# A change to a kernel

A Trainium2 kernel in Tile. Each change is traced through the code before it is run; then its result is given, and at the end why.

## The inputs

From the reference program:

~~~python
D_MODEL = 1024
BATCH = 1
SEQ = 2048
DEPTH = 1
D_MIX = D_MODEL
HEAD_DIM = 64
RWKV_WIDTH = D_MIX // 2
SB_WIDTH = D_MIX - RWKV_WIDTH
RWKV_HEADS = RWKV_WIDTH // HEAD_DIM
SB_HEADS = SB_WIDTH // HEAD_DIM
DECAY_LORA = 64
ICLR_LORA = 64
SHIFT_COLS = 3 * RWKV_WIDTH + DECAY_LORA + ICLR_LORA
RWKV_COLS = SHIFT_COLS + RWKV_WIDTH
SB_COLS = 4 * SB_WIDTH
IN_COLS = RWKV_COLS + SB_COLS
Q_BLOCK = 128
NORM_EPS = 1e-6
GN_EPS = 64e-5
kernel_name = "hymba_rwkv7_stickbreaking_adaln"
_drawn_inputs = setup_inputs
def setup_inputs(seed: int = 0) -> dict:
    key = jax.random.key(seed)
    ks = jax.random.split(key, 20)
    nrm = lambda k, shape, s: s * jax.random.normal(k, shape, jnp.float32)
    return {
        "x": nrm(ks[0], (BATCH, SEQ, D_MODEL), 1.0),
        "c": nrm(ks[1], (BATCH, D_MODEL), 1.0),
        "norm_g": 1.0 + nrm(ks[2], (DEPTH, D_MODEL), 0.05),
        "ada_w": nrm(ks[3], (DEPTH, D_MODEL, 3 * D_MODEL), 0.5 * D_MODEL ** -0.5),
        "ada_b": nrm(ks[4], (DEPTH, 3 * D_MODEL), 0.02),
        "w_in": nrm(ks[5], (DEPTH, D_MODEL, IN_COLS), D_MODEL ** -0.5),
        "w_out": nrm(ks[6], (DEPTH, D_MIX, D_MODEL), D_MIX ** -0.5),
        "tshift_mu": jax.random.uniform(ks[7], (DEPTH, SHIFT_COLS), jnp.float32),
        "decay_w0": jax.random.uniform(ks[8], (DEPTH, RWKV_WIDTH), jnp.float32, minval=-4.0, maxval=1.0),
        "decay_w2": nrm(ks[9], (DEPTH, DECAY_LORA, RWKV_WIDTH), 0.5 * DECAY_LORA ** -0.5),
        "iclr_a0": nrm(ks[10], (DEPTH, RWKV_WIDTH), 0.5),
        "iclr_a2": nrm(ks[11], (DEPTH, ICLR_LORA, RWKV_WIDTH), 0.5 * ICLR_LORA ** -0.5),
        "k_k": 0.85 + nrm(ks[12], (DEPTH, RWKV_WIDTH), 0.05),
        "k_a": 1.0 + nrm(ks[13], (DEPTH, RWKV_WIDTH), 0.05),
        "r_k": nrm(ks[14], (DEPTH, RWKV_HEADS, HEAD_DIM), 0.1),
        "rwkv_ln_w": 1.0 + nrm(ks[15], (DEPTH, RWKV_WIDTH), 0.05),
        "rwkv_ln_b": nrm(ks[16], (DEPTH, RWKV_WIDTH), 0.02),
        "sb_norm_g": 1.0 + nrm(ks[17], (DEPTH, SB_WIDTH), 0.05),
        "final_g": 1.0 + nrm(ks[18], (D_MODEL,), 0.05),
    }
def setup_inputs(seed=0):
    import zlib
    import numpy as np
    out = dict(_drawn_inputs(seed))
    spreads = {}
    factors = {'norm_g': 2.99,
     'ada_b': 3.179,
     'decay_w2': 5.08,
     'k_k': 64.0,
     'k_a': 5.847,
     'rwkv_ln_w': 33.825,
     'rwkv_ln_b': 64.0,
     'sb_norm_g': 34.506}
    for name, (base, spread) in spreads.items():
        noise = np.random.default_rng([zlib.crc32(name.encode()), seed]).standard_normal(out[name].shape)
        drawn = base * np.exp(spread * noise) if base else spread * noise
        out[name] = __import__('jax').numpy.asarray(drawn.astype(out[name].dtype))
    for name, factor in factors.items():
        out[name] = (out[name] * factor).astype(out[name].dtype)
    return out
~~~

## The kernel

This version passes the check below. Parts that the changes do not touch are left out, as marked.

~~~python
import math
from contextlib import ExitStack, contextmanager, nullcontext
import concourse.bass as bass
from concourse import mybir
from concourse.masks import make_identity
F32 = mybir.dt.float32
F32R = mybir.dt.float32r
F16 = mybir.dt.float16
BF16 = mybir.dt.bfloat16
I32 = mybir.dt.int32
AF = mybir.ActivationFunctionType
ALU = mybir.AluOpType
AX = mybir.AxisListType
PSUM = bass.MemoryType.PSUM
DRAM = bass.MemoryType.DRAM
P = 128
D = 1024
KB = D // P
TB = 512
NEG_E = -math.exp(-0.5)
def _bc(ap, shape):
    return ap.to_broadcast(shape)
def _side(*jobs):
    jobs = [[g, 0.0, float(t)] for g, t in jobs]
    while jobs:
        j = min(jobs, key=lambda x: x[1] / x[2])
        try:
            c = next(j[0])
        except StopIteration:
            jobs.remove(j)
            continue
        j[1] += c
        yield c
def _prio(tc, gen, off):
    while True:
        with tc.high_priority(off):
            try:
                c = next(gen)
            except StopIteration:
                return
        yield c
def _merge(*jobs):
    _run(_side(*jobs))
def _run(gen):
    for _ in gen:
        pass
class _Slots:
    def __init__(self, nc, base, words, used, bufs):
        self.nc, self.base, self.words, self.used, self.bufs = nc, base, words, used, bufs
        self.rings, self.made = {}, {}
    def tile(self, shape, dtype, name, tag=None, bufs=None):
        tag = tag or name
        n = self.bufs if bufs is None else bufs
        ring = self.rings.setdefault(tag, [[], 0])
        size = math.prod(shape[1:]) * (2 if dtype in (F16, BF16) else 4)
        if len(ring[0]) < n:
            ring[0].append(self.used[0])
            self.used[0] += -(-size // 32) * 32
            assert self.used[0] <= 4 * self.words
        o = ring[0][ring[1] % n]
        ring[1] += 1
        key = (o, str(dtype), tuple(shape))
        if key not in self.made:
            self.made[key] = self.nc.alloc_sbuf_tensor_at(f"kept_{name}{o}", shape, dtype, offset=self.base + o)
        t = self.made[key]
        return t[tuple(slice(None) for _ in shape)]
def trunk(nc, a, out):
    import concourse.tile as tile
    ctx = ExitStack()
    PE, V, A, G, DMA = nc.tensor, nc.vector, nc.scalar, nc.gpsimd, nc.sync
    S = a["x"].shape[1]
    NB = S // TB
# ... lines 73 to 75 left out
    words = 23848
    ctx.enter_context(nc.sbuf_tensor("kept", [P, words], F32))
    used = [0]
    cp, hp, wp = (_Slots(nc, base, words, used, n) for n in (1, max(NB, 4), 5))
    def dram(name, shape):
        return nc.dram_tensor(name, shape, F32, kind="Internal").ap()
    stage = ExitStack()
    tc = stage.enter_context(tile.TileContext(nc, schedule_with_timeline_sim=True, name="attention"))
    sm = stage.enter_context(tc.tile_pool(name="small", bufs=2))
    pp = stage.enter_context(tc.tile_pool(name="ps", bufs=2, space=PSUM))
    NM = [2, 2, 2]
    def mm_ps(name="mm"):
        return pp.tile([P, TB], F32, tag="mm", bufs=NM[0], name=name)
    def z_ps(name="z"):
        return pp.tile([P, TB], F32, tag="z", bufs=NM[1], name=name)
    def tr_ps(name="tr"):
        return pp.tile([P, TB], F32, tag="tr", bufs=NM[2], name=name)
    def av_ps(name="av"):
        return pp.tile([P, TB], F32, tag="av", bufs=1, name=name)
    ident = cp.tile([P, P], F32, name="ident")
    make_identity(nc, ident)
    ones = cp.tile([P, P], F32, name="ones")
    G.memset(ones, 1.0)
    mhalf = cp.tile([P, 8], F32, name="mhalf")
    G.memset(mhalf, -0.5)
    id2 = cp.tile([P, 64], F32, name="id2")
    V.tensor_copy(out=id2[0:64], in_=ident[0:64, 0:64])
    V.tensor_copy(out=id2[64:128], in_=ident[64:128, 64:128])
    crow = cp.tile([8, P], F32, name="crow")
    DMA.dma_start(out=crow, in_=a["c"][0].rearrange("(r c) -> r c", c=P))
    vecs = [("ng", a["norm_g"], 0, 8), ("bsc", a["ada_b"], D, 8),
            ("bsh", a["ada_b"], 0, 8), ("mu", a["tshift_mu"], 0, 13), ("w0", a["decay_w0"], 0, 4),
# ... lines 108 to 111 left out
    cps = tr_ps("cps")
    PE.transpose(cps[:, 0:8], crow, ident[0:8, 0:8])
    cact = cp.tile([P, 8], F32, name="cact")
    A.activation(out=cact, in_=cps[:, 0:8], func=AF.Sigmoid)
    V.tensor_tensor(out=cact, in0=cact, in1=cps[:, 0:8], op=ALU.mult)
    rows = cp.tile([P, P], F32, name="rows")
    col = {}
    r0 = 0
    for i, (nm, ap, off, n) in enumerate(vecs):
        src = ap.rearrange("o h n -> o (h n)") if len(ap.shape) == 3 else ap
        A.dma_start(out=rows[r0:r0 + n], in_=src[0, off:off + n * P].rearrange("(r c) -> r c", c=P))
        col[nm] = r0
        r0 += n
    pv_ps = tr_ps()
    PE.transpose(pv_ps[:, 0:nrow], rows[0:nrow], ident[0:nrow, 0:nrow])
    pv = cp.tile([P, nrow], F32, name="pv")
    V.tensor_copy(out=pv, in_=pv_ps[:, 0:nrow])
    def vec(nm, n=1, o=0):
        return pv[:, col[nm] + o:col[nm] + o + n]
    w0h = cp.tile([P, 4], F32, name="w0h")
    V.tensor_scalar(out=w0h, in0=vec("w0", 4), scalar1=0.5, scalar2=None, op0=ALU.mult)
    a0h = cp.tile([P, 4], F32, name="a0h")
    V.tensor_scalar(out=a0h, in0=vec("a0", 4), scalar1=0.5, scalar2=None, op0=ALU.mult)
    kah = cp.tile([P, 4], F32, name="kah")
    V.tensor_scalar(out=kah, in0=vec("ka", 4), scalar1=0.5, scalar2=None, op0=ALU.mult)
    kam = cp.tile([P, 4], F32, name="kam")
    V.tensor_scalar(out=kam, in0=vec("ka", 4), scalar1=-0.5, scalar2=1.0, op0=ALU.mult, op1=ALU.add)
    nkk = cp.tile([P, 4], F32, name="nkk")
    V.tensor_scalar(out=nkk, in0=vec("kk", 4), scalar1=-1.0, scalar2=None, op0=ALU.mult)
    mu1 = cp.tile([P, 13], F32, name="mu1")
# ... lines 142 to 144 left out
    def load_x(b):
        xs = []
        for i in range(4):
            xt = xp_.tile([P, D], F32, tag="xa", name="xt")
            DMA.dma_start(out=xt, in_=x2[b * TB + i * P:b * TB + (i + 1) * P])
            xs.append(xt)
        xblk[b] = xs
    sbk = stage.enter_context(ExitStack())
    kp = sbk.enter_context(tc.tile_pool(name="kv", bufs=1))
    xctx = ExitStack()
    xp_ = xctx.enter_context(tc.tile_pool(name="xp", bufs=10))
    def ada_rows(e, k):
        ad = xp_.tile([P, D], F32, tag="xa", name="ad")
        DMA.dma_start(out=ad, in_=ada_w[k * P:(k + 1) * P, e * D:(e + 1) * D])
        return ad
    macc = [None, None]
    def mod_row(e, k):
        ad = ada_rows(e, k)
        if k == 0:
            V.tensor_scalar(out=macc[e], in0=ad, scalar1=cact[:, 0:1], scalar2=None, op0=ALU.mult)
        else:
            V.scalar_tensor_tensor(out=macc[e], in0=ad, scalar=cact[:, k:k + 1], in1=macc[e],
                                   op0=ALU.mult, op1=ALU.add)
    mod = tr_ps("mod")
    for e in range(2):
        mrow = [f("mrow") for f in ((z_ps, z_ps) if e == 0 else (mm_ps, mm_ps))]
        for k in range(KB):
            ad = ada_rows(e, k)
            for i in range(2):
                PE.matmul(mrow[i][0:1], cact[:, k:k + 1], ad[:, i * TB:(i + 1) * TB], start=k == 0, stop=k == KB - 1)
        if e == 0:
            load_x(0)
        modr = xp_.tile([P, D], F32, tag="macc", bufs=2, name="modr")
        for i in range(2):
            A.activation(out=modr[0:1, i * TB:(i + 1) * TB], in_=mrow[i][0:1], func=AF.Copy)
        for m in range(8):
            PE.matmul(mod[:, 8 * e + m:8 * e + m + 1], modr[0:1, m * P:(m + 1) * P], ones[0:1, 0:1],
                      start=True, stop=True)
    shift = cp.tile([P, 8], F32, name="shift")
    V.tensor_tensor(out=shift, in0=mod[:, 0:8], in1=vec("bsh", 8), op=ALU.add)
    gk = cp.tile([P, 8], F32, name="gk")
    V.tensor_tensor(out=gk, in0=mod[:, 8:16], in1=vec("bsc", 8), op=ALU.add)
    V.scalar_tensor_tensor(out=gk, in0=gk, scalar=1.0, in1=vec("ng", 8), op0=ALU.add, op1=ALU.mult)
    bnd = cp.tile([P, 8], F32, name="bnd")
    ash = cp.tile([P, 8], F32, name="ash")
# ... lines 190 to 193 left out
    hsc = cp.tile([P, 8], F32, name="hsc")
    V.tensor_scalar(out=hsc.bitcast(I32), in0=bnd.bitcast(I32), scalar1=0x7F800000, scalar2=None,
                    op0=ALU.bitwise_and)
    his = cp.tile([P, 8], F32, name="his")
    V.tensor_scalar(out=his, in0=hsc, scalar1=2.0 ** -14, scalar2=None, op0=ALU.mult)
    V.reciprocal(out=hsc, in_=his)
    gs = cp.tile([P, 8], F32, name="gs")
    V.tensor_tensor(out=gs, in0=gk, in1=hsc, op=ALU.mult)
    shs = cp.tile([P, 8], F32, name="shs")
    V.tensor_tensor(out=shs, in0=shift, in1=hsc, op=ALU.mult)
    hm = cp.tile([P, 2, 64], F32, name="hm")
# ... lines 205 to 207 left out
    hm2 = cp.tile([P, 2], F32, name="hm2")
    V.tensor_copy(out=hm2, in_=hm[:, :, 0])
    xmask = cp.tile([P, 1, 2, 64], F32, name="xmask")
    fmask = cp.tile([P, 1, 64], F32, name="fmask")
    pidx = xp_.tile([P, 64], I32, tag="pidx", bufs=1, name="pidx")
    cidx = xp_.tile([P, 64], I32, tag="cidx", bufs=1, name="cidx")
# ... lines 214 to 221 left out
    def make_h(b):
        xs = xblk[b]
        for xt in xs:
            st6 = sm.tile([P, 2, 6], F32, name="xst6")
            mv = sm.tile([P, 2], F32, name="xmv")
# ... lines 227 to 229 left out
            ss = sm.tile([P, 1], F32, name="ss")
# ... lines 231 to 233 left out
            rs = sm.tile([P, 1], F32, name="rs")
            G.tensor_tensor(out=rs, in0=ss, in1=mhalf[:, 0:1], op=ALU.pow)
            if b < 2:
                A.activation(out=xt, in_=xt, func=AF.Copy, scale=rs)
            else:
                G.tensor_tensor(out=xt, in0=xt, in1=_bc(rs, [P, D]), op=ALU.mult)
        hh = hp.tile([P, KB, TB], F16, tag="hth", name="hh")
        hl = hp.tile([P, KB, TB], F16, tag="htl", name="hl")
        for k in range(KB):
# ... lines 243 to 245 left out
            h32 = xp_.tile([P, TB], F32, tag="h32", bufs=3, name="h32")
# ... lines 247 to 252 left out
    W = {}
    SB0 = 2176
    WCOL = {"q": (SB0, None), "k": (SB0 + 512, None), "v": (SB0 + 1024, None), "g": (SB0 + 1536, None),
            "r": (1664, None), "z": (1536, 12), "rr": (0, 0), "rk": (512, 4), "rv": (1024, 8)}
    def w_load(kind, j, early=False):
        c0 = WCOL[kind][0] + j * P
        if early:
            raw = xp_.tile([P, D], F32, tag="xa", name="raw").rearrange("p (k c) -> p k c", k=KB)
        else:
            raw = wp.tile([P, KB, P], F32, tag="raw", bufs=1, name="raw")
        DMA.dma_start(out=raw, in_=w_in[:, c0:c0 + P].rearrange("(k p) c -> p k c", p=P))
        wm = sm.tile([P, KB], F32, name="wm")
        V.tensor_reduce(out=wm, in_=raw, axis=AX.X, op=ALU.max, apply_absolute_value=True)
        V.tensor_tensor(out=wm, in0=wm, in1=his, op=ALU.mult)
        m1 = sm.tile([P, 1], F32, name="m1")
        V.tensor_reduce(out=m1, in_=wm, axis=AX.X, op=ALU.max)
        W[kind, j] = (raw, m1)
    def w_split(kind, j):
        raw, m1 = W[kind, j]
        wh = wp.tile([P, KB, P], F16, tag="wh", name="wh")
        wl = wp.tile([P, KB, P], F16, tag="wl", name="wl")
        dg = wl.rearrange("p k c -> p (k c)")[:, 0:2 * P].bitcast(F32)
        A.activation(out=dg, in_=ident, func=AF.Copy, scale=m1)
        yield 0.3
        tp = tr_ps("wtp")
        PE.matmul(tp[:, 0:P], ones, dg, start=True, stop=True)
        yield 0.2
        mx = sm.tile([P, 1], F32, name="mx")
        V.tensor_reduce(out=mx, in_=tp[:, 0:P], axis=AX.X, op=ALU.max)
        V.tensor_scalar(out=mx, in0=mx, scalar1=1e-30, scalar2=None, op0=ALU.max)
        p2 = sm.tile([P, 1], F32, name="p2")
        V.tensor_scalar(out=p2.bitcast(I32), in0=mx.bitcast(I32), scalar1=0x7F800000, scalar2=None,
                        op0=ALU.bitwise_and)
        uns = wp.tile([P, 1], F32, tag="uns", bufs=8, name="uns")
        V.tensor_scalar(out=uns, in0=p2, scalar1=2.0 ** -14, scalar2=None, op0=ALU.mult)
        ws = sm.tile([P, 1], F32, name="ws")
        V.reciprocal(out=ws, in_=uns)
        rk = sm.tile([P, KB, 1], F32, name="rkw")
        V.tensor_scalar(out=rk[:, :, 0], in0=his, scalar1=ws, scalar2=None, op0=ALU.mult)
        (V if kind == "k" and j == 0 else G).tensor_tensor(out=raw, in0=raw, in1=_bc(rk, [P, KB, P]), op=ALU.mult)
        A.activation(out=wh, in_=raw, func=AF.Copy)
        V.tensor_tensor(out=wl, in0=raw, in1=wh, op=ALU.subtract)
        W[kind, j] = (wh, wl, uns)
        m = WCOL[kind][1]
        if m is not None:
            um = wp.tile([P, 1], F32, tag="um", bufs=8, name="um")
            u1 = wp.tile([P, 1], F32, tag="u1", bufs=8, name="u1")
            V.tensor_tensor(out=um, in0=uns, in1=vec("mu", 1, m + j), op=ALU.mult)
            V.tensor_tensor(out=u1, in0=uns, in1=mu1[:, m + j:m + j + 1], op=ALU.mult)
            W[kind, j] += (um, u1)
    def w_prep(kind, j):
        w_load(kind, j, True)
        _run(w_split(kind, j))
    order = []
    def pin(ins):
        order.append(ins.ins)
    def pinned():
        for p, i in zip(order, order[1:]):
            tc.add_manual_dep(i, p.name, mybir.DependencyInfo(mybir.DependencyClass.NoSync,
                                                              mybir.DependencyReason.DATA), reason="order")
        order.clear()
    def inproj(w, b, name):
        wh, wl = w[0], w[1]
        ps = mm_ps(name)
        for k in range(KB):
            pin(PE.matmul(ps, wh[:, k], hth[b][:, k], start=k == 0, stop=False))
            pin(PE.matmul(ps, wh[:, k], htl[b][:, k], start=False, stop=False))
            pin(PE.matmul(ps, wl[:, k], hth[b][:, k], start=False, stop=k == KB - 1))
            yield 0.65
        return ps
    def inproj_tok(w, b, name):
        wh, wl = w[0], w[1]
        ps = mm_ps(name)
        for i in range(4):
            t = slice(i * P, (i + 1) * P)
            for k in range(KB):
                pin(PE.matmul(ps[:, t], hth[b][:, k, t], wh[:, k], start=k == 0, stop=False))
                pin(PE.matmul(ps[:, t], hth[b][:, k, t], wl[:, k], start=False, stop=False))
                pin(PE.matmul(ps[:, t], htl[b][:, k, t], wh[:, k], start=False, stop=k == KB - 1))
                if k % 4 == 3:
                    yield 0.65
        return ps
    ydram = [[dram(f"y{m}_{b}", [P, TB]) for b in range(NB)] for m in range(8)]
    zero1 = cp.tile([P, 1], F32, name="zero1")
    G.memset(zero1, 0.0)
    def shifted(pool, w, b, mrow, carry, dst, tag="t2", bufs=2):
        ps = yield from inproj(w, b, "pss")
        t2 = pool.tile([P, TB + 1], F32, tag=tag, bufs=bufs, name="t2")
        um, u1 = w[3], w[4]
        A.activation(out=t2[:, 1:TB + 1], in_=ps, func=AF.Copy, scale=um)
        V.tensor_copy(out=t2[:, 0:1], in_=carry)
        nxt = sm.tile([P, 1], F32, tag=f"carry{mrow}", bufs=2, name="nxt")
        V.tensor_copy(out=nxt, in_=t2[:, TB:TB + 1])
        V.scalar_tensor_tensor(out=dst, in0=ps, scalar=u1, in1=t2[:, 0:TB], op0=ALU.mult, op1=ALU.add)
        return nxt
# ... lines 348 to 350 left out
    NST = 4 * NB
    kst, vst, qst = {}, {}, {}
    def proj_q(n):
        j, b = divmod(n, NB)
        wq = W["q", j]
        qt = kp.tile([P, 2, 2, TB], F32R, tag="qt", bufs=2, name="qt")
        ps = yield from inproj(wq, b, "psq")
        A.activation(out=qt[:, 0, 0], in_=ps, func=AF.Copy, scale=wq[2])
        V.scalar_tensor_tensor(out=qt[:, 0, 1], in0=ps, scalar=wq[2], in1=qt[:, 0, 0].bitcast(F32),
                               op0=ALU.mult, op1=ALU.subtract)
        DMA.dma_start(out=qt[64:128, 1].bitcast(F32), in_=qt[64:128, 0].bitcast(F32))
        DMA.dma_start(out=qt[0:64, 1].bitcast(F32), in_=qt[64:128, 0].bitcast(F32))
        DMA.dma_start(out=qt[64:128, 0].bitcast(F32), in_=qt[0:64, 0].bitcast(F32))
        qst[n] = qt
    def proj_k(n):
        j, b = divmod(n, NB)
        wk = W["k", j]
        kt = kp.tile([P, 2, TB], F32R, tag="kt", bufs=NB + 1, name="kt")
        ps = yield from inproj(wk, b, "psk")
        lo = kp.tile([P, TB], F32R, tag="klo", bufs=1, name="klo")
        A.activation(out=kt[:, 0], in_=ps, func=AF.Copy, scale=wk[2])
        V.scalar_tensor_tensor(out=lo, in0=ps, scalar=wk[2], in1=kt[:, 0].bitcast(F32),
                               op0=ALU.mult, op1=ALU.subtract)
        DMA.dma_start(out=kt[64:128, 1].bitcast(F32), in_=kt[64:128, 0].bitcast(F32))
        DMA.dma_start(out=kt[0:64, 1].bitcast(F32), in_=lo[64:128].bitcast(F32))
        DMA.dma_start(out=kt[64:128, 0].bitcast(F32), in_=lo[0:64].bitcast(F32))
        kst[n] = kt
    def proj_v(n):
        j, b = divmod(n, NB)
        wv = W["v", j]
        vt = kp.tile([P, 4, 2, 2, 64], F32R, tag="vt", bufs=NB + 1, name="vt")
        ps = (yield from inproj_tok(wv, b, "psv")).rearrange("p (t h d) -> p t h d", t=4, h=2)
        A.activation(out=vt[:, :, :, 0, :], in_=ps, func=AF.Copy, scale=wv[2])
        V.scalar_tensor_tensor(out=vt[:, :, :, 1, :], in0=ps, scalar=wv[2],
                               in1=vt[:, :, :, 0, :].bitcast(F32), op0=ALU.mult, op1=ALU.subtract)
        vst[n] = vt
    def proj_g(kind, j, b, pool):
        wg = W[kind, j]
        ps = yield from inproj(wg, b, "psg")
        sg = pool.tile([P, TB], F32, tag="sg", bufs=2, name="sg")
        A.activation(out=sg, in_=ps, func=AF.Sigmoid, scale=wg[2])
        V.scalar_tensor_tensor(out=sg, in0=ps, scalar=wg[2], in1=sg, op0=ALU.mult, op1=ALU.mult)
        DMA.dma_start(out=ydram[j if kind == "r" else 4 + j][b], in_=sg)
    first = []
    def combine(j, b, pool):
        if pool is None:
            both = wp.tile([P, 2, TB], F32, tag="raw", bufs=1, name="both")
            ol, sg = both[:, 0].rearrange("p (q c) -> p q c", q=4), both[:, 1]
        else:
            ol = pool.tile([P, 4, P], F32, tag="ol", bufs=1, name="ol")
            sg = pool.tile([P, TB], F32, tag="sgl", bufs=1, name="sgl")
        DMA.dma_start(out=ol, in_=bass.AP(tensor=odram.tensor, offset=odram.offset + b * TB * TB + j * P,
                                          ap=[[TB, P], [P * TB, 4], [1, P]]))
        DMA.dma_start(out=sg, in_=ydram[4 + j][b])
        for _ in range(1 if pool is None else 3):
            yield 0.8
        tp = tr_ps()
        with tc.issue_after(first[0]) if first else nullcontext():
            for q in range(4):
                PE.transpose(tp[:, q * P:(q + 1) * P], ol[:, q], ident)
        yield 0.45
        V.scalar_tensor_tensor(out=sg, in0=tp, scalar=vec("sbg", 1, j), in1=sg, op0=ALU.mult, op1=ALU.mult)
        DMA.dma_start(out=ydram[4 + j][b], in_=sg)
    NS, NU, LEAD, LAG = 11, 6, 7, 1
# ... lines 415 to 417 left out
    held = []
    def step(n):
        if n not in steps:
            b = n % NB
            steps[n] = ([(h, kb) for h in range(2) for kb in range(b, -1, -1)], {}, {}, {})
        return steps[n]
    def scores(n, i, sb):
        j, b = divmod(n, NB)
        groups, att, carry, _ = step(n)
        qt = qst[n]
# ... lines 428 to 430 left out
        diag = kb == b
        nk = (q + 1) * P if diag else TB
        qs = slice(q * P, (q + 1) * P)
        z = z_ps()
        pin(PE.matmul(z[:, 0:nk], qt[:, h, 0, qs], kt[:, h, 0:nk], start=True, stop=False))
        pin(PE.matmul(z[:, 0:nk], qt[:, h, 1, qs], kt[:, h, 0:nk], start=False, stop=True))
        u = sb.tile([P, TB + 1], F32, tag="u", bufs=NU, name="u")
        s = sb.tile([P, TB], F32, tag="s", bufs=NS, name="s")
# ... lines 439 to 442 left out
        if diag:
# ... lines 444 to 446 left out
            V.tensor_tensor_scan(out=ur, data0=ur, data1=mr, initial=u[:, nk:nk + 1], op0=ALU.mult, op1=ALU.max)
        else:
            G.tensor_copy(out=u[:, nk:nk + 1], in_=carry[h, q][:, 0:1])
            V.tensor_tensor_scan(out=ur, data0=ur, data1=mr, initial=u[:, nk:nk + 1], op0=ALU.mult, op1=ALU.bypass)
        G.tensor_tensor(out=s[:, 0:nk], in0=s[:, 0:nk], in1=u[:, 1:nk + 1], op=ALU.mult)
        carry[h, q] = u
        att[gi, q] = s
        return 0.45 * nk / TB
    def turn(n, i, sb):
        b = n % NB
# ... lines 457 to 463 left out
        ah = sb.tile([P, TB], F32R, tag="ah", bufs=LAG + 1, name="ah")
        al = sb.tile([P, TB], F32R, tag="al", bufs=LAG + 1, name="al")
# ... lines 466 to 468 left out
    def weigh(sb, n, i, ah, al, r):
# ... lines 470 to 480 left out
        if last:
            if h == 0:
                avs["o"] = sb.tile([P, TB], F32, tag="o2", bufs=1, name="o2")
            hs = slice(64 * h, 64 * h + 64)
            lo = sb.tile([P, TB], F32, tag="ot", bufs=1, name="olo")
# ... lines 486 to 489 left out
    def finish(n, o2, sb):
# ... lines 491 to 494 left out
        o8 = sb.tile([P, 8, 64], F32, tag="o2", bufs=1, name="otok")
        A.activation(out=o8.rearrange("p a d -> p (a d)"), in_=tp, func=AF.Copy)
        on = sb.tile([P, TB], F32, tag="ot", bufs=1, name="on").rearrange("p (t d) -> p t d", t=8)
        G.tensor_tensor(out=on, in0=o8, in1=o8, op=ALU.mult)
        ssq = sm.tile([P, 8, 1], F32, name="ssq")
        V.tensor_reduce(out=ssq[:, :, 0], in_=on, axis=AX.X, op=ALU.add)
        V.tensor_scalar(out=ssq, in0=ssq, scalar1=1.0 / 64, scalar2=1e-6, op0=ALU.mult, op1=ALU.add)
        rsq = sm.tile([P, 8, 1], F32, name="rsq")
        G.tensor_tensor(out=rsq[:, :, 0], in0=ssq[:, :, 0], in1=mhalf, op=ALU.pow)
        G.tensor_tensor(out=on, in0=o8, in1=_bc(rsq, [P, 8, 64]), op=ALU.mult)
        DMA.dma_start(out=bass.AP(tensor=odram.tensor, offset=odram.offset + 4 * b * TB + j * P,
                                  ap=[[4 * NB * TB, P], [TB, 4], [1, P]]),
                      in_=on.rearrange("p (t h) d -> p t (h d)", h=2))
    def attend(n, sb):
        p0 = seq.index((n, 0))
        p1 = p0 + 8 * (n % NB + 1)
# ... lines 511 to 513 left out
        for p in range(p0, p1):
# ... lines 515 to 520 left out
            if len(held) > LAG:
                weigh(sb, *held.pop(0))
            yield 0.43
        if n == NST - 1:
            while held:
                weigh(sb, *held.pop(0))
    def gate_row():
        macc.append(xp_.tile([P, D], F32, tag="macc", bufs=2, name="macc"))
        gr = xp_.tile([P, D], F32, tag="macc", bufs=2, name="gr")
        DMA.dma_start(out=gr[0:1], in_=a["ada_b"][:, 2 * D:3 * D])
        for k in range(KB):
            mod_row(2, k)
        for e in range(2):
            gps = mm_ps("gps")
            PE.matmul(gps[0:1], ones[:, 0:1], macc[2][:, e * TB:(e + 1) * TB], start=True, stop=True)
            V.tensor_tensor(out=gr[0:1, e * TB:(e + 1) * TB], in0=gps[0:1], in1=gr[0:1, e * TB:(e + 1) * TB],
                            op=ALU.add)
        DMA.dma_start(out=gdram.rearrange("(o k) c -> o (k c)", o=1), in_=gr[0:1])
    def proj_qkv(n):
        yield from proj_k(n)
        yield from proj_v(n)
        yield from proj_q(n)
    def make_hs(*bs):
        for b in bs:
            yield from make_h(b)
            if b + 2 < NB:
                load_x(b + 2)
    for kind in "kvq":
        w_prep(kind, 0)
    load_x(1)
    _run(make_hs(0))
    _merge((make_hs(1), 3.6), (proj_qkv(0), 15.6))
    w_load("g", 0, True)
    _merge((make_hs(*range(2, NB)), 3.6 * (NB - 2)), (proj_qkv(1), 15.6), (w_split("g", 0), 0.3))
    gate_row()
    order.clear()
    xctx.close()
    cz = [zero1]
    def proj_z(b, pool):
        z2 = pool.tile([P, TB], F32, tag="sg", bufs=2, name="z2")
        cz[0] = yield from shifted(pool, W["z", 0], b, "z", cz[0], z2, "u", NU)
        DMA.dma_start(out=lzd[b], in_=z2)
    def fill(n, sb):
        j, b = divmod(n, NB)
        end = j == NB - 1
        def g(kind, gb):
            return proj_g(kind, j, gb, sb)
        def kqv(m):
            yield from proj_k(m)
            yield from proj_q(m)
            yield from proj_v(m)
        if b == 0:
            if j > 0:
                yield from w_split("g", j)
            w_load("r", j)
            yield from kqv(n + 1 if j > 0 else 2)
        if b == 1:
            yield from kqv(n + 1 if j > 0 else 3)
            yield from g("g", 2 if j > 0 else 3)
        if b == 2:
            yield from w_split("r", j)
            w_load("z" if end else "k", 0 if end else j + 1)
            if j > 0:
                yield from kqv(n + 1)
            yield from g("g", 3 if j > 0 else 2)
            yield from g("r", 3)
            yield from g("r", 2)
        if b == 3 and not end:
            yield from w_split("k", j + 1)
            w_load("q", j + 1)
            yield from g("g", 1)
            yield from w_split("q", j + 1)
            w_load("v", j + 1)
            yield from proj_k(n + 1)
            yield from w_split("v", j + 1)
            w_load("g", j + 1)
            yield from proj_q(n + 1)
            yield from proj_v(n + 1)
            yield from g("g", 0)
            yield from g("r", 0)
            yield from g("r", 1)
        if b == 3 and end:
            yield from w_split("z", 0)
            w_load("rk", 0)
            yield from g("g", 1)
            yield from proj_z(0, sb)
            yield from proj_z(1, sb)
            yield from g("r", 1)
            yield from w_split("rk", 0)
            w_load("rr", 0)
            yield from g("g", 0)
            yield from g("r", 0)
            yield from w_split("rr", 0)
            w_load("rv", 0)
            yield from proj_z(2, sb)
            yield from w_split("rv", 0)
            yield from proj_z(3, sb)
        if j > 0:
            yield from combine(j - 1, b, sb)
    def fill_work(n):
        j, b = divmod(n, NB)
        if n == NST - 1:
            return 5.2 * 8 + 4.6
        return 5.2 * ((3, 4, 6, 7)[b] - 3 * (n == 2)) + 2.85 * (j > 0) + (0.5, 0, 0.5, 1.4)[b]
    dts = []
    with tc.tile_pool(name="sb", bufs=2) as sb:
        dmask = pp.tile([P, TB], F32, tag="dmask", bufs=1, name="dmask")
        dm = sb.tile([P, TB], F32, tag="ot", bufs=1, name="dm")
# ... lines 629 to 632 left out
        for n in range(NST):
            b = n % NB
            _merge((attend(n, sb), 8.6 + 10.48 * b), (fill(n, sb), fill_work(n)))
            if n == 1:
                zeros = sb.tile([P, TB], F32, tag="ot", bufs=1, name="zeros")
# ... lines 638 to 644 left out
    pinned()
    sbk.close()
    HS = [slice(0, 64), slice(64, 128)]
    stage.close()
    stage = ExitStack()
    tc = stage.enter_context(tile.TileContext(nc, name="rwkv"))
    sm = stage.enter_context(tc.tile_pool(name="small", bufs=2))
    dp = stage.enter_context(tc.tile_pool(name="dram", bufs=1, space=DRAM))
    pp = stage.enter_context(tc.tile_pool(name="ps", bufs=2, space=PSUM))
    NM[:] = [3, 2, 2]
    rwk = stage.enter_context(ExitStack())
    rc = rwk.enter_context(tc.tile_pool(name="rwc", bufs=1, reuse_waits="tile"))
    rst = rc.tile([P, TB], F32, name="rst")
# ... lines 658 to 660 left out
    w2 = rc.tile([P, P], F32, name="w2")
    for m in range(2):
        DMA.dma_start(out=w2[HS[m]], in_=w2d[m][:, 0:P])
    w2h = rc.tile([P, 2, TB], F32R, name="w2h")
    w2l = rc.tile([P, TB], F32R, name="w2l")
    lzs = [dp.tile([2, P, TB], F32, name=f"lzs{b}") for b in range(NB)]
    def split_w2():
        for m in range(2):
            raw = rp_.tile([P, TB], F32, tag="kn", name="w2r")
            for h in range(2):
                DMA.dma_start(out=raw[HS[h]], in_=w2d[m])
            G.tensor_copy(out=w2h[:, m], in_=raw)
            G.tensor_tensor(out=w2l[HS[m]], in0=raw[HS[m]], in1=w2h[HS[m], m].bitcast(F32), op=ALU.subtract)
    def split_lz(b, lz):
        hi = rp_.tile([P, TB], F32, tag="kn", name="lzh").bitcast(F32R)
        lo = rp_.tile([P, TB], F32, tag="tmp", name="lzl").bitcast(F32R)
        A.activation(out=hi, in_=lz, func=AF.Copy)
        G.tensor_tensor(out=lo, in0=lz, in1=hi.bitcast(F32), op=ALU.subtract)
        for m, t in ((0, hi), (1, lo)):
            DMA.dma_start(out=lzs[b][0, HS[m]], in_=t[0:64].bitcast(F32))
            DMA.dma_start(out=lzs[b][1, HS[1 - m]], in_=t[64:128].bitcast(F32))
    rw = rwk.enter_context(tc.tile_pool(name="rw", bufs=1, reuse_waits="tile"))
    rpk = ExitStack()
    rp_ = rpk.enter_context(tc.tile_pool(name="rp", bufs=1, reuse_waits="tile"))
    ep = rp_.tile([P, 8, 65], F32, name="ep")
    G.memset(ep[:, :, 0:1], 1.0)
    pr = rp_.tile([64, 2 * 256 + 80], F32, name="pr")
    G.memset(pr, 0.0)
    G.memset(pr[:, 256:512:17], 1.0)
    pb = rp_.tile([64, 256 + 80], F32, name="pb")
    G.memset(pb, 0.0)
    def view(t, o, *dims):
        return bass.AP(tensor=t.tensor, offset=t.offset + o, ap=[list(t.ap[0])] + [list(d) for d in dims])
    def invert():
        pt = rp_.tile([64, 512], F32, tag="pt", name="pt")
        yb = rp_.tile([64, 64], F32, tag="yb", name="yb")
        o = 256
        def mult(out, a, c):
            V.tensor_tensor(out=out, in0=a, in1=c, op=ALU.mult)
        def addup(out, a):
            V.tensor_reduce(out=out, in_=a, axis=AX.X, op=ALU.add)
# ... lines 702 to 726 left out
    def burst():
        traced = tc.nc.cur_bb.bb.instructions
        last = traced[-1]
        with tc.high_priority(400):
            yield
        start = next(k for k in reversed(range(len(traced))) if traced[k] is last) + 1
        mms = behind + [i for i in traced[start:] if i.engine == first[0].engine]
        behind[:] = mms[-1:]
        for p, i in zip(mms, mms[1:]):
            tc.add_manual_dep(i, p.name, mybir.DependencyInfo(mybir.DependencyClass.NoSync,
                                                              mybir.DependencyReason.DATA), reason="burst")
    mtt = rw.tile([P, 8, P], F32, name="mtt")
    G.memset(mtt, 0.0)
    s0 = rc.tile([P, 64], F32, name="s0")
    G.memset(s0, 0.0)
    def cv8(ap):
        return ap.rearrange("p (c t) -> p c t", t=64)
    blk, car = {}, {}
    def rw_start(j):
        bork = rp_.tile([P, P], F32, tag="bork", bufs=2, name="bork")
        V.tensor_scalar(out=bork, in0=hm.rearrange("p h d -> p (h d)"), scalar1=vec("rk", 1, j),
                        scalar2=None, op0=ALU.mult)
        car[j] = [zero1, zero1, zero1, bork]
    def stage_p(n):
        j, b = divmod(n, NB)
        B = blk[n] = {}
        X = V if n == 0 else G
# ... lines 754 to 756 left out
        if j == 0:
            lz = rp_.tile([P, TB], F32, tag="th", name="lz")
            A.dma_start(out=lz, in_=lzd[b])
        else:
            lz = [rp_.tile([P, TB], F32R, tag=t, name="lz" + t) for t in ("lw", "th")]
            for m in range(2):
                DMA.dma_start(out=lz[m].bitcast(F32), in_=lzs[b][m])
        rt = rp_.tile([P, TB], F32, tag="rt", name="rt")
        kt = rp_.tile([P, TB], F32, tag="kt", name="kt")
        vt = B["vt"] = rw.tile([P, TB], F32, tag="vt", bufs=2, name="vt")
        ar = B["ar"] = rw.tile([P, 2, 8, 64], F32, tag="ar", bufs=2, name="ar")
        bk = B["bk"] = rw.tile([P, 8, 2, 64], F32, tag="bk", name="bk")
        dc = B["dc"] = sm.tile([P, 8, 1], F32, tag="dc", bufs=4, name="dc")
        def shift_in(i, w, name, dst):
            cr[i] = yield from shifted(rp_, w, b, name, cr[i], dst)
# ... lines 772 to 777 left out
        def lora(m, name):
            ps = mm_ps(name)
            if j == 0:
                ins = PE.matmul(ps, w2[HS[m]], lz[HS[m]], start=True, stop=True)
            else:
                ins = PE.matmul(ps, w2h[:, m, js], lz[m], start=True, stop=False)
            return ps, ins.ins
        def rates():
# ... lines 786 to 793 left out
            lw = rate["lw"] = rp_.tile([P, TB], F32, tag="lw", name="lw")
            A.activation(out=lw, in_=pw, func=AF.Tanh, scale=0.5, bias=w0h[:, j:j + 1])
            th = rate["th"] = rp_.tile([P, TB], F32, tag="th", name="th")
# ... lines 797 to 802 left out
        def keys():
            lw, th = rate["lw"], rate["th"]
            kn = rp_.tile([P, TB], F32, tag="kn", name="kn")
            A.activation(out=kn, in_=kt, func=AF.Copy, scale=nkk[:, j:j + 1])
            sq = rp_.tile([P, TB], F32, tag="tmp", name="sq")
            A.activation(out=sq, in_=kn, func=AF.Square)
            ks = rp_.tile([P, TB + 1], F32, tag="t2", bufs=2, name="ks")[:, 0:TB]
# ... lines 810 to 815 left out
            nt = rp_.tile([P, 8, 1], F32, name="nt")
            V.tensor_scalar(out=nt[:, :, 0], in0=pn[:, 0:8], scalar1=1e-24, scalar2=-2.0, op0=ALU.max, op1=ALU.mult)
            V.reciprocal(out=nt, in_=nt)
            nr = rp_.tile([P, TB], F32, tag="tmp", name="nr")
# ... lines 820 to 841 left out
        xv = rw.tile([P, TB], F32, tag="xv", name="xv")
        V.tensor_tensor(out=xv, in0=pbo, in1=vt, op=ALU.mult)
        B["xv"] = dp.tile([P, TB], F32, tag="xvd", bufs=4, name="xvd")
        DMA.dma_start(out=B["xv"], in_=xv)
    def stage_x(n):
        B = blk[n]
        ar, bk, dt = B["ar"], B["bk"], dts[n % 2]
        mt = B["mt"] = rw.tile([P, 2, 4, 2, 2, 64], F32, tag="mt", bufs=2, name="mt")
        mn = B["mn"] = []
        for g in range(2):
            mn.append(rw.tile([P, 2, 2, 2, 64], F32, tag="mn", bufs=4, name="mn"))
# ... lines 853 to 866 left out
        dn = dp.tile([2, 8, 65, 64], F32, tag="dn", bufs=2, name="dn")
# ... lines 868 to 877 left out
        t16 = B["t16"] = rw.tile([P, 2, 8, 64], F32, tag="t16", name="t16")
# ... lines 879 to 881 left out
    IH = [(i, h) for i in range(4) for h in range(2)]
    def stage_t(n):
        B = blk[n]
# ... lines 885 to 894 left out
        zg = B["zg"] = rw.tile([P, 2, 4, 2, 64], F32, tag="zg", name="zg")
# ... lines 896 to 901 left out
        ab = B["ab"] = rw.tile([P, 4, 2, 2, 64], F32, tag="ab", name="ab")
# ... lines 903 to 916 left out
    def stage_l(n):
        B = blk[n]
        mn, t16 = B["mn"], B["t16"]
        rf = B["rf"] = rw.tile([P, 8, 64], F32, tag="rf", name="rf")
# ... lines 921 to 927 left out
        ft = rw.tile([P, 8, 64], F32, tag="ft", name="ft")
# ... lines 929 to 946 left out
    def stage_z(n):
        B = blk[n]
        ar, rf, ab, zg, mt, dc = (B[k] for k in ("ar", "rf", "ab", "zg", "mt", "dc"))
        at = rw.tile([P, 4, 2, 64], F32, tag="at", name="at")
# ... lines 951 to 964 left out
        rq = B["rq"] = rw.tile([P, 8, 64], F32, tag="rq", name="rq")
# ... lines 966 to 989 left out
        n0 = B["n0"] = rw.tile([P, 8, 64], F32, tag="n0", name="n0")
        V.tensor_tensor(out=n0, in0=np_, in1=_bc(dc, [P, 8, 64]), op=ALU.mult)
        y0 = B["y0"] = rw.tile([P, 4, 2, 64], F32, tag="y0", name="y0")
# ... lines 993 to 995 left out
    def stage_c(n):
        b = n % NB
        B = blk[n]
        rq, n0, y0, dc = (B[k] for k in ("rq", "n0", "y0", "dc"))
        sall = rw.tile([P, 8, 64], F32, tag="sall", bufs=2, name="sall")
        before = [s0 if b == 0 else state[0]] + [sall[:, ch] for ch in range(7)]
# ... lines 1002 to 1017 left out
        ysb = B["ysb"] = rw.tile([P, 4, 2, 64], F32, tag="ysb", name="ysb")
# ... lines 1019 to 1021 left out
    def stage_g(n):
        j, b = divmod(n, NB)
        B = blk.pop(n)
        ysb = B["ysb"]
        xv = rw.tile([P, TB], F32, tag="xv", name="xvr")
        DMA.dma_start(out=xv, in_=B["xv"])
        gv = rw.tile([P, TB], F32, tag="gv", name="gv")
        DMA.dma_start(out=gv, in_=ydram[j][b])
        st6 = sm.tile([P, 8, 6], F32, name="st6")
        mv = sm.tile([P, 8, 2], F32, name="mv")
# ... lines 1032 to 1034 left out
        vr = sm.tile([P, 8, 1], F32, name="vr")
# ... lines 1036 to 1048 left out
    def stage_pw(n):
        j, b = divmod(n, NB)
        if b == 0:
            rw_start(j)
        yield from stage_p(n)
        if j < 3:
            if b > 0:
                yield from w_split(("rk", "rr", "rv")[b - 1], j + 1)
            if b < 3:
                w_load(("rk", "rr", "rv")[b], j + 1)
    def stage_gtl(n):
        gn = stage_g(n - 1) if n > 0 else iter(())
        yield 1.0
        yield next(gn, 0)
        if n + 1 < NST:
            yield from stage_t(n + 1)
        yield from gn
        if n + 1 < NST:
            yield from stage_l(n + 1)
            while n >= 0 and n not in chained:
                yield 0.3
            yield from stage_z(n + 1)
    def combines():
        for b in range(NB):
            yield from combine(3, b, None)
# ... lines 1074 to 1076 left out
    def load_wout(k2):
        wh = hp.tile([P, 2, D], F32R, tag="hth", name="woh")
        wl = hp.tile([P, 2, D], F32R, tag="htl", name="wol")
        for e in range(2):
            k = 2 * k2 + e
            raw = wp.tile([P, D], F32, tag="raw", bufs=1, name="wor")
# ... lines 1083 to 1090 left out
    def load_y(b, e):
        yt = []
        for m2 in range(4):
            if (b, e) == (0, 0):
                t = wp.tile([P, 2, 2 * P], F32, tag="wh" if m2 < 2 else "wl", name="yt")
            else:
                t = op.tile([P, 2, 2 * P], F32, tag="yt", bufs=4, name="yt")
            for m in range(2):
                DMA.dma_start(out=t[:, m], in_=ydram[2 * m2 + m][b][:, 2 * e * P:2 * (e + 1) * P])
            yt.append(t)
        ys[b, e] = yt
    def split_y(b, i):
        hi, lo = [], []
        yt = ys[b, i // 2]
        for m4 in range(2):
            h = wp.tile([P, 4, P], F32R, tag="wh", name="yh")
            l = wp.tile([P, 4, P], F32R, tag="wl", name="yl")
# ... lines 1108 to 1115 left out
    def out_proj(b):
# ... lines 1117 to 1120 left out
        for i in range(4):
            yh, yl = nxt
            ro = slice(b * TB + i * P, b * TB + (i + 1) * P)
            xt = op.tile([P, D], F32, tag="xr", bufs=2, name="xr")
            DMA.dma_start(out=xt, in_=x2[ro])
            for n in range(2):
# ... lines 1127 to 1137 left out
                yg = op.tile([P, TB], F32, tag="yg", bufs=1, name="yg")
                V.tensor_tensor(out=yg, in0=ps, in1=gate[:, ns], op=ALU.mult)
                G.tensor_tensor(out=xt[:, ns], in0=xt[:, ns], in1=yg, op=ALU.add)
            junk = wp.tile([P, D], F32, tag="raw", bufs=1, name="junk")
            ss = sm.tile([P, 1], F32, name="ssf")
            A.activation(out=junk, in_=xt, func=AF.Square, accum_out=ss)
            V.tensor_scalar(out=ss, in0=ss, scalar1=1.0 / D, scalar2=1e-6, op0=ALU.mult, op1=ALU.add)
            rs = sm.tile([P, 1], F32, name="rsf")
# ... lines 1146 to 1148 left out
    for n in range(NST):
# ... lines 1150 to 1159 left out
        if n + 3 == NST:
            load_y(0, 0)
            rpk.close()
            op = rwk.enter_context(tc.tile_pool(name="op", bufs=1, reuse_waits="tile"))
            gate = op.tile([P, D], F32, name="gate")
            A.dma_start(out=gate, in_=gdram.rearrange("(o k) c -> o (k c)", o=1).to_broadcast([P, D]))
            fg = op.tile([P, D], F32, name="fg")
# ... lines 1167 to 1171 left out
_INS = ["x", "c", "norm_g", "ada_w", "ada_b", "w_in", "w_out", "tshift_mu", "decay_w0", "decay_w2",
        "iclr_a0", "iclr_a2", "k_k", "k_a", "r_k", "rwkv_ln_w", "rwkv_ln_b", "sb_norm_g", "final_g"]
def kernel(**inputs):
# ... lines 1175 to 1179 left out
    for name in _INS:
        arr = np.ascontiguousarray(inputs[name])
        arrays[f"in_{name}"] = arr
        aps[name] = nc.dram_tensor(f"in_{name}", arr.shape, mybir.dt.from_np(arr.dtype), kind="ExternalInput").ap()
    o = nc.dram_tensor("out_0", inputs["x"].shape, F32, kind="ExternalOutput").ap()
# ... lines 1185 to 1188 left out
~~~

## The check

Each version is built for the chip and then run in the instruction-level simulator with its race detector on. The run must end, and the outputs must be finite and agree with the reference within bounds. A version can fail by a data race, a semaphore race, a deadlock, NaN or inf, wrong values, a read of memory that it has not written, or a refusal by the build. The simulator fills memory that was never written with NaN and refuses most reads of bytes that still belong to an earlier tile. Tile gives a tile its slot at its first write; tiles of one tag take their slots in the order in which the code first writes them, while other ready work may be reordered; a deadlock over slots is found when the kernel is built.

## Change 1, to the kernel above

~~~diff
--- before.py
+++ after.py
@@ -73,7 +73,7 @@
     x2, out2 = a["x"][0], out[0]
     w_in, ada_w, w_out = a["w_in"][0], a["ada_w"][0], a["w_out"][0]
     base = -(-nc.sbuf_base // 32) * 32
-    words = 23848
+    words = 23592
     ctx.enter_context(nc.sbuf_tensor("kept", [P, words], F32))
     used = [0]
     cp, hp, wp = (_Slots(nc, base, words, used, n) for n in (1, max(NB, 4), 5))
@@ -83,8 +83,11 @@
     tc = stage.enter_context(tile.TileContext(nc, schedule_with_timeline_sim=True, name="attention"))
     sm = stage.enter_context(tc.tile_pool(name="small", bufs=2))
     pp = stage.enter_context(tc.tile_pool(name="ps", bufs=2, space=PSUM))
-    NM = [2, 2, 2]
+    NM = [1, 3, 2]
+    early = [True]
     def mm_ps(name="mm"):
+        if early[0]:
+            return z_ps(name)
         return pp.tile([P, TB], F32, tag="mm", bufs=NM[0], name=name)
     def z_ps(name="z"):
         return pp.tile([P, TB], F32, tag="z", bufs=NM[1], name=name)
@@ -101,7 +104,11 @@
     id2 = cp.tile([P, 64], F32, name="id2")
     V.tensor_copy(out=id2[0:64], in_=ident[0:64, 0:64])
     V.tensor_copy(out=id2[64:128], in_=ident[64:128, 64:128])
-    crow = cp.tile([8, P], F32, name="crow")
+    sbk = stage.enter_context(ExitStack())
+    kp = sbk.enter_context(tc.tile_pool(name="kv", bufs=1))
+    xctx = ExitStack()
+    rowp = xctx.enter_context(tc.tile_pool(name="rows", bufs=1))
+    crow = rowp.tile([8, P], F32, name="crow")
     DMA.dma_start(out=crow, in_=a["c"][0].rearrange("(r c) -> r c", c=P))
     vecs = [("ng", a["norm_g"], 0, 8), ("bsc", a["ada_b"], D, 8),
             ("bsh", a["ada_b"], 0, 8), ("mu", a["tshift_mu"], 0, 13), ("w0", a["decay_w0"], 0, 4),
@@ -114,7 +121,7 @@
     cact = cp.tile([P, 8], F32, name="cact")
     A.activation(out=cact, in_=cps[:, 0:8], func=AF.Sigmoid)
     V.tensor_tensor(out=cact, in0=cact, in1=cps[:, 0:8], op=ALU.mult)
-    rows = cp.tile([P, P], F32, name="rows")
+    rows = rowp.tile([P, P], F32, name="rows")
     col = {}
     r0 = 0
     for i, (nm, ap, off, n) in enumerate(vecs):
@@ -149,9 +156,6 @@
             DMA.dma_start(out=xt, in_=x2[b * TB + i * P:b * TB + (i + 1) * P])
             xs.append(xt)
         xblk[b] = xs
-    sbk = stage.enter_context(ExitStack())
-    kp = sbk.enter_context(tc.tile_pool(name="kv", bufs=1))
-    xctx = ExitStack()
     xp_ = xctx.enter_context(tc.tile_pool(name="xp", bufs=10))
     def ada_rows(e, k):
         ad = xp_.tile([P, D], F32, tag="xa", name="ad")
@@ -167,7 +171,7 @@
                                    op0=ALU.mult, op1=ALU.add)
     mod = tr_ps("mod")
     for e in range(2):
-        mrow = [f("mrow") for f in ((z_ps, z_ps) if e == 0 else (mm_ps, mm_ps))]
+        mrow = [f("mrow") for f in ((z_ps, z_ps) if e == 0 else (z_ps, av_ps))]
         for k in range(KB):
             ad = ada_rows(e, k)
             for i in range(2):
@@ -273,7 +277,8 @@
         wl = wp.tile([P, KB, P], F16, tag="wl", name="wl")
         dg = wl.rearrange("p k c -> p (k c)")[:, 0:2 * P].bitcast(F32)
         A.activation(out=dg, in_=ident, func=AF.Copy, scale=m1)
-        yield 0.3
+        yield 0.6
+        yield 0.6
         tp = tr_ps("wtp")
         PE.matmul(tp[:, 0:P], ones, dg, start=True, stop=True)
         yield 0.2
@@ -411,7 +416,7 @@
         yield 0.45
         V.scalar_tensor_tensor(out=sg, in0=tp, scalar=vec("sbg", 1, j), in1=sg, op0=ALU.mult, op1=ALU.mult)
         DMA.dma_start(out=ydram[4 + j][b], in_=sg)
-    NS, NU, LEAD, LAG = 11, 6, 7, 1
+    NS, NU, LEAD, LAG = 10, 6, 5, 2
     seq, steps = [], {}
     for n in range(NST):
         seq += [(n, i) for i in range(8 * (n % NB + 1))]
@@ -563,12 +568,15 @@
     def fill(n, sb):
         j, b = divmod(n, NB)
         end = j == NB - 1
+        def paused(gen):
+            yield from gen
+            yield 0.8
         def g(kind, gb):
-            return proj_g(kind, j, gb, sb)
+            return paused(proj_g(kind, j, gb, sb))
         def kqv(m):
-            yield from proj_k(m)
-            yield from proj_q(m)
-            yield from proj_v(m)
+            yield from paused(proj_k(m))
+            yield from paused(proj_q(m))
+            yield from paused(proj_v(m))
         if b == 0:
             if j > 0:
                 yield from w_split("g", j)
@@ -591,11 +599,11 @@
             yield from g("g", 1)
             yield from w_split("q", j + 1)
             w_load("v", j + 1)
-            yield from proj_k(n + 1)
+            yield from paused(proj_k(n + 1))
             yield from w_split("v", j + 1)
             w_load("g", j + 1)
-            yield from proj_q(n + 1)
-            yield from proj_v(n + 1)
+            yield from paused(proj_q(n + 1))
+            yield from paused(proj_v(n + 1))
             yield from g("g", 0)
             yield from g("r", 0)
             yield from g("r", 1)
@@ -603,8 +611,8 @@
             yield from w_split("z", 0)
             w_load("rk", 0)
             yield from g("g", 1)
-            yield from proj_z(0, sb)
-            yield from proj_z(1, sb)
+            yield from paused(proj_z(0, sb))
+            yield from paused(proj_z(1, sb))
             yield from g("r", 1)
             yield from w_split("rk", 0)
             w_load("rr", 0)
@@ -612,17 +620,18 @@
             yield from g("r", 0)
             yield from w_split("rr", 0)
             w_load("rv", 0)
-            yield from proj_z(2, sb)
+            yield from paused(proj_z(2, sb))
             yield from w_split("rv", 0)
-            yield from proj_z(3, sb)
+            yield from paused(proj_z(3, sb))
         if j > 0:
             yield from combine(j - 1, b, sb)
     def fill_work(n):
         j, b = divmod(n, NB)
         if n == NST - 1:
-            return 5.2 * 8 + 4.6
-        return 5.2 * ((3, 4, 6, 7)[b] - 3 * (n == 2)) + 2.85 * (j > 0) + (0.5, 0, 0.5, 1.4)[b]
+            return 6.0 * 8 + 5.6
+        return 6.0 * ((3, 4, 6, 7)[b] - 3 * (n == 2)) + 2.85 * (j > 0) + (1.5, 0, 1.5, 4.4)[b]
     dts = []
+    early[0] = False
     with tc.tile_pool(name="sb", bufs=2) as sb:
         dmask = pp.tile([P, TB], F32, tag="dmask", bufs=1, name="dmask")
         dm = sb.tile([P, TB], F32, tag="ot", bufs=1, name="dm")
~~~

### Trace

**Step 1. The hunks in order.**
- `words` goes from 23848 to 23592, so "kept" loses 256 words (1024 bytes) per partition.
- `NM = [1, 3, 2]`: tag "mm" gets one bank, "z" three, "tr" two. While `early[0]` holds, `mm_ps` returns a "z" tile.
- `crow` and `rows` move from `cp` to a pool `rowp`. `sbk`, `kp` and `xctx` open earlier.
- `mrow` for e == 1 becomes one "z" and one "av" tile.
- `w_split` yields 0.6 twice where it yielded 0.3 once.
- NS 11→10, LEAD 7→5, LAG 1→2. Tags "s", "ah" and "al" follow.
- `paused` adds a 0.8 yield after projections.
- `fill_work` is rescaled. `early[0] = False` comes before the "sb" pool.

**Step 2. Kept bytes.** `crow` is [8,128] F32 and `rows` is [128,128] F32, 512 bytes per partition each. Together they are 1024 bytes, exactly the 256 words removed. The assert `self.used[0] <= 4 * self.words` keeps its slack.

**Step 3. Row pool lifetime.** Are `rows` or `crow` read after `xctx.close()`? `crow` is read by `PE.transpose(cps[:, 0:8], crow, ...)` and `rows` by `PE.transpose(pv_ps[:, 0:nrow], rows[0:nrow], ...)`, both early. Later code uses `pv`. The pool is entered before `xp_` and both close together, with `kp` outside, so nesting is a stack.

**Step 4. PSUM banks.** Attention has mm 1 + z 3 + tr 2 + av 1 + dmask 1 = 8 banks, each tile [128,512] F32 = 2 KiB. Early on, "mm" is unused. The second stage resets `NM[:] = [3, 2, 2]` with `early[0]` False, the same as before. Space holds.

**Step 5. Early users.** For e == 0, two "z" tiles are accumulated and copied to `modr`. For e == 1 there are one "z" and one "av". Each is a separate bank, so the open groups do not share a zero region (the Trainium skill's PSUM page clears bits per bank and quadrant). `gate_row` reads `gps` at once. `mod` is a "tr" tile held until `shift` and `gk`, as before. Nothing in this part waits on itself.

**Step 6. SB pool space.** "s" drops one 2048-byte slot. "ah" and "al" add one each, 4096 bytes. That is net +2048, less 1024 from "kept". Growth is 1024 bytes per partition; the total cannot be formed from printed lines.

**Step 7. One "mm" bank in the pinned order.** `inproj` and `scores` both wrap their matmuls in `pin`, and `pinned()` chains every entry of `order`. PE order therefore equals code order for these. With one bank, the first matmul of a projection waits for the previous projection's `ps` readers. For `proj_q` these are `A.activation(out=qt[:, 0, 0], in_=ps, ...)` and the subtract into `qt[:, 0, 1]`, which first need a "qt" slot, and "qt" has `bufs=2`.
Question: can that slot's release depend on a score matmul pinned behind the waiting projection?

**Step 8. fill(0), which makes q(2).** qt(0) and qt(1) hold both slots, so qt(2) needs all eight scores of step 0 done. fill_work(0) = 6.0·3 + 1.5 = 19.5. proj_k takes 8·0.65 + 0.8 = 6.0, proj_q another 6.0, so proj_v(2) begins at 12.0/19.5 = 0.615. `attend(0)` weighs 8.6 for 8 turns and is then near turn 5. With scores running LEAD = 5 ahead, index 7 is written at about turn 2. The scores precede proj_v(2), so this trip closes.

**Step 9. fill(1), which makes q(3).** qt(2) has qt(0)'s slot and is needed by attend(2), so qt(3) needs qt(1) released. Its last reader is scores(1, 15): `8 * (n % NB + 1)` gives 16 entries, and the last group has h = 1. fill_work(1) = 6.0·4 = 24. proj_k(3) covers 0 to 6.0 and proj_q(3) 6.0 to 12.0, so the first matmul of proj_v(3) is written at 12.0/24 = 0.5. `attend(1)` weighs 8.6 + 10.48 = 19.08. Its 16 turns are two alike halves (h = 0, h = 1), so at ratio 0.5 it is near turn 8. Running 5 ahead gives scores up to about index 13; index 15 comes near turn 10.

**Step 10. Does the lead really bound the scores?** The lines of `attend` that issue scores are left out. The slot counts speak to it: a group has four query blocks, so four live "s" tiles plus a lead of 7 makes the old NS of 11. Four plus 5 is 9 against the new NS of 10. Reaching index 15 at turn 8 needs a lead of 7, beyond the declared 5. A guard on missing `qst` could only make scores later.

**Step 11. The cycle.** The PE order is psq(3) matmuls, psv(3)'s first matmul, then scores(1, 15).
- psv(3)'s matmul waits for the only "mm" bank, held by psq(3).
- psq(3) is released by ACT and Vector instructions that write qt(3).
- qt(3) has no slot until every accessor of qt(1) is done, scores(1, 15) included.
- scores(1, 15) is chained after psv(3)'s matmul.

The pause of 0.8 delays proj_v(3), but `fill_work` was scaled from 5.2 to 6.0, so the ratio stays 0.5. Formerly psv(3) had the second bank, free from psk(3). The next user of psq(3)'s bank was `g("g", 3)` at 15.6/20.8 = 0.75, near turn 12, where a lead of 7 had already written index 15.

**Step 12. Later trips.** For j > 0, `kqv(n + 1)` needs qt(n − 1), whose scores belong to a finished attend, so it closes. In fill with b == 3, q(n+1) likewise needs qt(n−1), and it closes. "vt" and "kt" have NB + 1 = 5 slots, and a LAG of 2 delays the readers by turns only.

**Step 13. LAG = 2.** "ah" and "al" take `bufs=LAG + 1` = 3, matching `if len(held) > LAG`. The bodies of `turn`, `weigh` and `finish` are partly left out. On printed lines nothing is overwritten early.

**Step 14. Weighing.** Space, early tiles and moved rows hold. The fault is the cycle of step 11: single "mm" bank, two "qt" slots, pinned PE order and a lead of 5, met in fill(1). It does not depend on timing, only on code order, with some doubt from the left-out lines of `attend`. The forecast is a slot deadlock found when the kernel is built.

Verdict before the run: it deadlocks (chance of passing: 27 in 100).

### Result

The version deadlocked.

~~~text
DeadlockException: Deadlock detected!
Tile qt_1750 (needed by I-1852, InstActivation from kernel.py::363) is waiting for a slot of tag 'qt' (without tag= or offset=, a tile's tag is its name) of pool 'kv' (bufs=2); all of that tag's slots are held by qt_1091, qt_1354.
Tile psv_1869 (needed by I-1870, InstMatmult from kernel.py::334) is waiting for a slot of tag 'mm' of pool 'ps' (bufs=1); all of that tag's slots are held by psq_1751.
If the tiles on a line above must be live at the same time, raise bufs= for their tag or give some of them another tag.
  line 1194, in kernel: trunk(nc, aps, o)
  line 657, in trunk: stage.close()
~~~

## Trying a fix

Step 11 found it: the `qt` line is `qt_1750`, likely q(3), whose slots `qt_1091` and `qt_1354` are held; the `mm` line is `psv_1869` behind `psq_1751`, in PE order before scores(1, 15). A repair can put the projection after q(3) behind that score; proj_v(3) first does so without space.

~~~diff
--- before.py
+++ after.py
@@ -584,5 +584,10 @@
             yield from kqv(n + 1 if j > 0 else 2)
         if b == 1:
-            yield from kqv(n + 1 if j > 0 else 3)
+            if j > 0:
+                yield from kqv(n + 1)
+            else:
+                yield from paused(proj_k(3))
+                yield from paused(proj_v(3))
+                yield from paused(proj_q(3))
             yield from g("g", 2 if j > 0 else 3)
         if b == 2:
~~~

The first matmul behind psq(3) becomes that of `g("g", 3)`, at 18/24 = 0.75, near turn 12; a lead of 5 writes index 15 by about turn 10. The margin is about two turns and rests on left-out lines of `attend`. No slot or byte is added. A fault that this one hid remains possible: the "u" slots that `proj_z` shares, or the LAG of 2. These keep the chance moderate. Chance of passing: 77 in 100.

The patched version passed the check.

The run confirms that writing v before q in `fill(1)` removes the deadlock in the checker; it was not run on a chip. The patch cures the fault for the check and keeps every line of change 1. It gives up the early place of q(3), now written at 12 to 18 of 24. The margin of "about two turns" is an estimate that rests on left-out lines of `attend`. The `kqv(... 2)` call in `fill(0)` keeps its order, and the run shows that it may.

## Why change 1 failed

The rule that decides the case is that a tile waits for its tag's slot while PE runs the pinned matmuls in code order. So the last matmul that reads the old "qt" tile has to be written before the next user of the single "mm" bank. The slot half comes from the message, the order half from `pin` and `pinned()`. In the kernel before the change, two "mm" banks protected the k, q, v order.

On a chip. The build stops while the instructions are being ordered, so no program exists and nothing reaches a chip.

The trace in hindsight. Step 11 decided it, with the counts of step 9, and the message confirms both waits that the step names.

Recounted: 1024 bytes moved, 8 banks, 19.5 and 24 of fill work, 12.0/24 = 0.5, 15.6/20.8 = 0.75 and net +1024 bytes all agree.

Step 10 took the lead from the slot counts, and step 9's turn estimate also rests on left-out lines of `attend`. The message names no step or score. The patched version moves only q(3) and leaves the trip of q(2) as it was, and it passes. That bears out the reading that the stuck tile was q(3), and step 8's claim that the trip of q(2) closes. The doubts of steps 6 and 13, over the space total and LAG 2, are eased by the same run, since the patched version keeps both.

To carry over. When a PSUM tag drops to one bank under a pinned matmul order, follow each tile whose reader must first get a slot elsewhere, and check that the last matmul freeing that slot is written before the next user of the bank, counting turns with the new lead.
